# A change to a kernel

A Trainium2 kernel in raw Bass. Each change is traced through the code before it is run; then its result is given, and at the end why.

## The inputs

From the reference program:

~~~python
D_MODEL = 1024
BATCH = 1
SEQ = 512
DEPTH = 1
DEC_BATCH = 1
DEC_SEQ = 256
PAST_LEN = 128
A_HEADS = 4
A_HD = 64
A_VD = 2 * A_HD
A_ROT = A_HD // 4
A_THETA = 500000.0
Q_BLOCK = 128
R_HEADS = 4
R_DK = 64
R_DV = 2 * R_DK
R_CHUNK = 128
R_THETA = 10000.0
N_GROUPS = 4
EXPERTS_PER_GROUP = 8
N_EXPERTS = N_GROUPS * EXPERTS_PER_GROUP
TOP_K = 2
D_EXPERT = 512
EXPERT_BLOCK = 256
EPS = 1e-6
A_QK_W = A_HEADS * 2 * A_HD
A_V_W = A_HEADS * A_VD
R_QK_W = R_HEADS * R_DK
R_V_W = R_HEADS * R_DV
IN_WIDTHS = (A_QK_W, A_QK_W, A_V_W, R_QK_W, R_QK_W, R_V_W, R_V_W, D_MODEL, D_MODEL)
D_IN = sum(IN_WIDTHS)
kernel_name = 'hybrid_diffattn_retention_hmoe'
_drawn_inputs = setup_inputs
def setup_inputs(seed: int = 0) -> dict:
    key = jax.random.key(seed)
    ks = jax.random.split(key, 24)
    f32 = jnp.float32
    def nrm(k, shape, scale):
        return jax.random.normal(k, shape, f32) * scale
    base_decay = jnp.log(-jnp.log1p(-(2.0 ** (-5.0 - jnp.arange(R_HEADS, dtype=f32)))))
    return {
        'x_prompt': nrm(ks[0], (BATCH, SEQ, D_MODEL), 1.0),
        'x_sample': nrm(ks[1], (DEC_BATCH, DEC_SEQ, D_MODEL), 1.0),
        'attn_norm_g': 1.0 + nrm(ks[2], (DEPTH, D_MODEL), 0.02),
        'w_in': nrm(ks[3], (DEPTH, D_MODEL, D_IN), D_MODEL ** -0.5),
        'lam_q1': nrm(ks[4], (DEPTH, A_HD), 0.1),
        'lam_k1': nrm(ks[5], (DEPTH, A_HD), 0.1),
        'lam_q2': nrm(ks[6], (DEPTH, A_HD), 0.1),
        'lam_k2': nrm(ks[7], (DEPTH, A_HD), 0.1),
        'subln_g': 1.0 + nrm(ks[8], (DEPTH, A_VD), 0.02),
        'ret_decay_f': base_decay[None, :] + nrm(ks[9], (DEPTH, R_HEADS), 0.05),
        'ret_decay_b': base_decay[None, :] + nrm(ks[10], (DEPTH, R_HEADS), 0.05),
        'w_pa': nrm(ks[11], (DEPTH, A_V_W, D_MODEL), A_V_W ** -0.5),
        'w_pb': nrm(ks[12], (DEPTH, R_V_W, D_MODEL), R_V_W ** -0.5),
        'w_out': nrm(ks[13], (DEPTH, D_MODEL, D_MODEL), D_MODEL ** -0.5),
        'ffn_norm_g': 1.0 + nrm(ks[14], (DEPTH, D_MODEL), 0.02),
        'w_rg': nrm(ks[15], (DEPTH, D_MODEL, N_GROUPS), D_MODEL ** -0.5),
        'b_rg': nrm(ks[16], (DEPTH, N_GROUPS), 0.01),
        'w_re': nrm(ks[17], (DEPTH, N_GROUPS, D_MODEL, EXPERTS_PER_GROUP), D_MODEL ** -0.5),
        'b_re': nrm(ks[18], (DEPTH, N_GROUPS, EXPERTS_PER_GROUP), 0.01),
        'w1': nrm(ks[19], (DEPTH, N_EXPERTS, D_MODEL, D_EXPERT), D_MODEL ** -0.5),
        'w3': nrm(ks[20], (DEPTH, N_EXPERTS, D_MODEL, D_EXPERT), D_MODEL ** -0.5),
        'w2': nrm(ks[21], (DEPTH, N_EXPERTS, D_EXPERT, D_MODEL), D_EXPERT ** -0.5),
        'final_norm_g': 1.0 + nrm(ks[22], (D_MODEL,), 0.02),
    }
def setup_inputs(seed=0):
    import zlib
    import numpy as np
    out = dict(_drawn_inputs(seed))
    spreads = {}
    factors = {'subln_g': 2.948,
     'b_rg': 15.713,
     'b_re': 7.74,
     'final_norm_g': 22.544,
     'ffn_norm_g': 2.703}
    for name, (base, spread) in spreads.items():
        noise = np.random.default_rng([zlib.crc32(name.encode()), seed]).standard_normal(out[name].shape)
        drawn = base * np.exp(spread * noise) if base else spread * noise
        out[name] = jnp.asarray(drawn.astype(out[name].dtype))
    for name, factor in factors.items():
        out[name] = (out[name] * factor).astype(out[name].dtype)
    return out
~~~

## The kernel

This version passes the check below. Parts that the changes do not touch are left out, as marked.

~~~python
from contextlib import ExitStack
import concourse.bass as bass
from concourse import mybir
F32 = mybir.dt.float32
F32R = mybir.dt.float32r
I32 = mybir.dt.int32
U32 = mybir.dt.uint32
ALU = mybir.AluOpType
ACT = mybir.ActivationFunctionType
AX = mybir.AxisListType
P = 128
D = 1024
KC = D // P
SEQS = (512, 256)
T = sum(SEQS)
NT = T // P
H = 4
HD = 64
VD = 128
D_IN = 5120
NCH = D_IN // 512
C_Q, C_V, C_R, C_VR, C_GR, C_GA, C_GB = 0, 1024, 1536, 2048, 2560, 3072, 4096
NG, EPG = 4, 8
NE = NG * EPG
FF = 512
CAP = 64
MAXB = T // CAP
NOV = (2 * T) // (CAP + 1)
NB = NE + NOV
CODES = 1024
RING = 3
EW = 12288
EPS = 1e-6
LAM_INIT = 0.8 - 0.6
KB = 1024
RELW = 7 * P
PIECE = 2048
RAWS = 6
HLS = 4
ZP = 2 * NCH
PP = 8
PRE = ZP + PP
P_HI = (3, 0, 1, 2)
P_LO = (0, 1, 2, 3)
# ... lines 45 to 51 left out
NCST = _n
# ... lines 53 to 55 left out
    def put(name, v):
        a, b = _c[name]
        t[:, a:b] = v
# ... lines 59 to 79 left out
def hybrid_layer(nc, A):
    ctx = ExitStack()
    base = (nc.sbuf_base + 63) // 64 * 64
    RAW_O, HL_O, D_O, E_O = 0, 48 * KB, 112 * KB, 160 * KB
    def at(name, off, shape, dt=F32):
        return nc.alloc_sbuf_tensor_at(name, shape, dt, offset=base + off)
# ... lines 86 to 95 left out
    CST_O = E_O
    cst = at("cst", CST_O, [P, NCST])
    W_O = CST_O + (NCST * 4 + 63) // 64 * 64
    off = [W_O]
    def small(name, shape, dt=F32):
        n = 4
        for s in shape[1:]:
            n *= s
        t = at(name, off[0], shape, dt)
        off[0] += (n + 31) // 32 * 32
        return t
# ... lines 107 to 129 left out
    F_O = off[0]
    FREE = 212800 - F_O
# ... lines 132 to 182 left out
    REL_O = CST_O + _c["rel"][0] * 4
# ... lines 184 to 197 left out
    ps = [ctx.enter_context(nc.psum_tensor(f"ps{i}", [P, 512], F32)) for i in range(8)]
    def C(name):
        a, b = _c[name]
        return cst[:, a:b]
    ident = C("ident")
    z_d = nc.dram_tensor("z_scratch", [T, D_IN], F32, kind="Internal").ap()
    xn_d = nc.dram_tensor("xn_scratch", [T, 2, D], F32, kind="Internal").ap()
    xn_halves = xn_d.rearrange("t k (h n) -> (t k h) n", h=2)
    x2_d = nc.dram_tensor("x2_scratch", [T, D], F32, kind="Internal").ap()
    y_d = nc.dram_tensor("y_scratch", [T, 2, D], F32, kind="Internal").ap()
    y_halves = y_d.rearrange("t k (h n) -> (t k h) n", h=2)
    def sem(name):
        return ctx.enter_context(nc.semaphore(name))
    with ctx:
        s_cst = sem("s_cst")
        s_par = sem("s_par")
        s_x = [sem(f"s_xt{t}") for t in range(NT)]
        s_raw = [sem(f"s_raw{s}") for s in range(RAWS)]
        s_hi = sem("s_hi")
        s_lo = sem("s_lo")
        s_pe = sem("s_pe")
        s_sq = sem("s_sq")
        s_dv = sem("s_dv")
        s_rstd1 = sem("s_rstd1")
        s_xs = sem("s_xs")
        s_nT = sem("s_nT")
        s_nth = sem("s_nth")
        s_ntc = sem("s_ntc")
        s_ntl = sem("s_ntl")
        s_zmm = sem("s_zmm")
        s_zev = sem("s_zev")
        s_zst = [sem(f"s_zst{s}") for s in range(4)]
        s_zlq = [sem(f"s_zlq{s}") for s in range(2)]
        s_zlv = [sem(f"s_zlv{s}") for s in range(2)]
        s_decay = sem("s_decay")
        s_lame = sem("s_lame")
        s_warg = sem("s_warg")
        s_wexp = sem("s_wexp")
        s_gsub = sem("s_gsub")
        s_rotv = sem("s_rotv")
        s_rotp = sem("s_rotp")
        s_pl = sem("s_pl")
        s_osq = sem("s_osq")
        s_sg = sem("s_sg")
        s_silu = sem("s_silu")
        s_rstd2 = sem("s_rstd2")
        s_ony = sem("s_ony")
        s_qT = sem("s_qT")
        s_qTc = sem("s_qTc")
        s_sc = sem("s_sc")
        s_sc0 = sem("s_sc0")
        s_mx = sem("s_mx")
        s_ex = sem("s_ex")
        s_a = sem("s_a")
        s_aT = sem("s_aT")
        s_aTc = sem("s_aTc")
        s_o = sem("s_o")
        s_oc = sem("s_oc")
        s_rs = sem("s_rs")
        s_rm = sem("s_rm")
        s_ry = sem("s_ry")
        s_ryc = sem("s_ryc")
        s_on = sem("s_on")
        s_oT = sem("s_oT")
        s_oTh = sem("s_oTh")
        s_oTl = sem("s_oTl")
        s_gl = [sem(f"s_gl{s}") for s in range(2)]
        s_gs = sem("s_gs")
        s_pm = sem("s_pm")
        s_mgd = sem("s_mgd")
        s_mT = sem("s_mT")
        s_mTh = sem("s_mTh")
        s_mTl = sem("s_mTl")
        s_xr = sem("s_xr")
        s_w = sem("s_w")
        s_x2 = sem("s_x2")
        s_x2s = [sem(f"s_x2s{s}") for s in range(3)]
        s_x2l = sem("s_x2l")
        s_rp = sem("s_rp")
        s_wrg = sem("s_wrg")
        s_ini = sem("s_ini")
        s_sq2 = sem("s_sq2")
        s_rr = sem("s_rr")
        s_rst = [sem(f"s_rst{s}") for s in range(2)]
        s_rTm = sem("s_rTm")
        s_rTc = sem("s_rTc")
        s_lg = sem("s_lg")
        s_rx = sem("s_rx")
        s_re = sem("s_re")
        s_Ab = sem("s_Ab")
        s_rk = sem("s_rk")
        s_bc = sem("s_bc")
        s_br = sem("s_br")
        s_tb = sem("s_tb")
        s_tbm = sem("s_tbm")
        s_ic = sem("s_ic")
        s_nb = sem("s_nb")
        s_sgm = sem("s_sgm")
        s_w1 = [sem(f"s_w1{s}") for s in range(RING)]
        s_w3 = [sem(f"s_w3{s}") for s in range(RING)]
        s_w2 = [sem(f"s_w2{s}") for s in range(RING)]
        s_c13 = sem("s_c13")
        s_cw2 = sem("s_cw2")
        s_ga = sem("s_ga")
        s_gb = sem("s_gb")
        s_gc = sem("s_gc")
        s_gx = sem("s_gx")
        s_idx = sem("s_idx")
        s_tx = sem("s_tx")
        s_xt = sem("s_xt")
        s_13 = sem("s_13")
        s_sge = sem("s_sge")
        s_hm = sem("s_hm")
        s_hh = sem("s_hh")
        s_hT = sem("s_hT")
        s_hTc = sem("s_hTc")
        s_y = sem("s_y")
        s_yc = sem("s_yc")
        s_ys = sem("s_ys")
        s_md = sem("s_md")
        s_zr = sem("s_zr")
        s_is = sem("s_is")
        s_ids = sem("s_ids")
        s_g1 = [sem(f"s_g1{t}") for t in range(NT)]
        s_c2 = sem("s_c2")
        s_sq3 = sem("s_sq3")
        s_yl = sem("s_yl")
        s_gf = sem("s_gf")
        s_out = sem("s_out")
        block = ctx.enter_context(nc.Block())
        x_tiles = [A["x_prompt"][0, t * P:(t + 1) * P, :] for t in range(4)] + \
                  [A["x_sample"][0, t * P:(t + 1) * P, :] for t in range(2)]
        o_tiles = [A["y_prompt"][0, t * P:(t + 1) * P, :] for t in range(4)] + \
                  [A["y_sample"][0, t * P:(t + 1) * P, :] for t in range(2)]
        w_in = A["w_in"][0].rearrange("(p c) n -> p c n", c=KC)
        w_out = A["w_out"][0].rearrange("(p c) n -> p c n", c=KC)
        w_pab = [A[n][0].rearrange("(h p) n -> p h n", p=P) for n in ("w_pa", "w_pb")]
        e_w = [A[n][0].rearrange("e (h p c) f -> e p h (c f)", h=2, p=P) for n in ("w1", "w3", "w2")]
        O_BANK = ((2, 3, 2, 3), (5, 7, 4, 6))
        def expert_of(eng, b):
            return eng.value_load(served[0:1, bass.ds(b, 1)], min_val=0, max_val=NE)
        SEQ_T0 = (0, 4)
        SEQ_NT = (4, 2)
        ITS = [(s, h, qt) for s in range(2) for h in range(H) for qt in range(SEQ_NT[s])]
        def rotary(eng, link, v, half, cs, sn, tmp):
            groups = v.shape[1]
            x1, x2_ = v[:, :, 0:half], v[:, :, half:2 * half]
            cb, sb = (a.unsqueeze(1).to_broadcast([P, groups, half]) for a in (cs, sn))
            r = [tmp[:, k, :].rearrange("p (g d) -> p g d", d=half) for k in range(4)]
            eng.tensor_tensor(r[0], x1, cb, ALU.mult)
            eng.tensor_tensor(r[1], x2_, sb, ALU.mult)
            eng.tensor_tensor(r[2], x2_, cb, ALU.mult)
            link(eng.tensor_tensor(r[3], x1, sb, ALU.mult))
            eng.tensor_tensor(x1, r[0], r[1], ALU.subtract)
            link(eng.tensor_tensor(x2_, r[2], r[3], ALU.add))
        @block.sync
        def _(sp):
            for t in range(2):
                sp.dma_start(xin[:, t, :], x_tiles[t]).then_inc(s_x[t], 16)
            sp.dma_start(cst[:, :], A["consts"]).then_inc(s_cst, 16)
            sp.dma_start(gn1[:, :], A["attn_norm_g"][0].rearrange("(p c) -> p c", c=KC)).then_inc(s_par, 16)
            sp.dma_start(gsub[:, :], A["subln_g"][0].rearrange("(p c) -> p c", c=1)).then_inc(s_par, 16)
            sp.dma_start(decay[:, 0:4], A["ret_decay_f"].partition_broadcast(P)[:, 0, :]).then_inc(s_par, 16)
            sp.dma_start(decay[:, 4:8], A["ret_decay_b"].partition_broadcast(P)[:, 0, :]).then_inc(s_par, 16)
            for k, n in enumerate(("lam_q1", "lam_k1", "lam_q2", "lam_k2")):
                sp.dma_start(lamr[:, k, :], A[n].partition_broadcast(P)[:, 0, :]).then_inc(s_par, 16)
            def z_piece(i, j):
                c = bass.ds(i * 1024 + (j // 2) * 512, 512)
                sp.dma_start(raw[j][:, :].rearrange("p (c n) -> p c n", n=512),
                             w_in[:, 4 * (j % 2):4 * (j % 2) + 4, c]).then_inc(s_raw[j], 16)
            z_piece(0, 0)
            for t in range(2, NT):
                sp.dma_start(xin[:, t, :], x_tiles[t]).then_inc(s_x[t], 16)
                if t == 3:
                    z_piece(0, 1)
            z_piece(0, 2)
            z_piece(0, 3)
            def z_pieces(i):
                for j in range(4):
                    sp.wait_ge(s_lo, 4 * i + (j - 3))
                    z_piece(i, j)
            with sp.Fori(1, NCH // 2 - 1) as i:
                z_pieces(i)
            def z_rows(s, dst, c0, n, done):
                t0, nt = SEQ_T0[s], SEQ_NT[s]
                rows = z_d[t0 * P:(t0 + nt) * P, :].rearrange("(t p) n -> p t n", p=P)
                sp.dma_start(dst[s][:, :, :], rows[:, :, c0:c0 + n]).then_inc(done[s], 16)
            for k in range(4):
                sp.wait_ge(s_zst[k], 16 * 6 * NT // 4)
            z_rows(0, zqk, C_Q, 1024, s_zlq)
            z_rows(0, zr, C_R, 512, s_zlq)
            z_pieces(NCH // 2 - 1)
            sp.wait_ge(s_zmm, NCH * NT)
            z_rows(0, zv, C_V, 512, s_zlv)
            z_rows(0, zvr, C_VR, 512, s_zlv)
            z_rows(0, zgr, C_GR, 512, s_zlv)
            sp.wait_ge(s_lo, ZP)
            z_rows(1, zqk, C_Q, 1024, s_zlq)
            z_rows(1, zr, C_R, 512, s_zlq)
            z_rows(1, zv, C_V, 512, s_zlv)
            z_rows(1, zvr, C_VR, 512, s_zlv)
            z_rows(1, zgr, C_GR, 512, s_zlv)
            def p_piece(p):
                slot = (3 + p) % RAWS
                dst = raw[slot][:, :].rearrange("p (c n) -> p c n", n=512)
                if p < 4:
                    src = w_pab[p % 2][:, :, (p // 2) * 512:(p // 2) * 512 + 512]
                else:
                    q = p - 4
                    src = w_out[:, 4 * (q % 2):4 * (q % 2) + 4, (q // 2) * 512:(q // 2) * 512 + 512]
                sp.dma_start(dst, src).then_inc(s_raw[slot], 16)
            def gate_half(k):
                m, t = k // NT, k % NT
                if k >= 2:
                    sp.wait_ge(s_mgd, k - 1)
                rows = z_d[t * P:(t + 1) * P, C_GA:C_GA + 2 * D].rearrange("p (b n) -> p b n", b=2)
                sp.dma_start(gat[k % 2][:, :, :], rows[:, :, m * 512:(m + 1) * 512]).then_inc(s_gl[k % 2], 16)
# ... lines 415 to 442 left out
            def weight(x, slot, k, done):
                c = slot * EW + k * 2 * PIECE
                sp.dma_start(rawe[:, c:c + 2 * PIECE].rearrange("p (h n) -> p h n", h=2),
                             e_w[k][bass.ds(x, 1)][0]).then_inc(done[slot], 16)
            def expert(p, x, slot=None):
                held = not isinstance(p, int) or p >= RING
                slot = p % RING if slot is None else slot
                if held:
                    sp.wait_ge(s_c13, 2 * p - (2 * RING - 2))
                weight(x, slot, 0, s_w1)
                weight(x, slot, 1, s_w3)
                if held:
                    sp.wait_ge(s_cw2, p - (RING - 1))
                weight(x, slot, 2, s_w2)
            def x2_out(t):
                sp.dma_start(x2_d[t * P:(t + 1) * P, :], x2[t % 3][:, :]).then_inc(s_x2s[t % 3], 16)
# ... lines 459 to 477 left out
            with sp.Fori(0, 2) as i:
                for q in range(12):
                    expert(12 * i + (8 + q), 3 * i + (EPG * (q % NG) + 2 + q // NG), (8 + q) % RING)
            sp.wait_ge(s_c13, 2 * NE - 4)
            sp.wait_ge(s_cw2, NE - 2)
            for s in range(3):
# ... lines 484 to 494 left out
        def _(pe):
            def split_mm(out, ah, al, bh, bl, first, last):
                pe.matmul(out, ah, bh, start=first, stop=False)
                pe.matmul(out, ah, bl, start=False, stop=False)
                return pe.matmul(out, al, bh, start=False, stop=last)
# ... lines 500 to 540 left out
            def to_columns(s):
                for g in range(12):
                    G = 12 * s + g
# ... lines 544 to 551 left out
            def outputs_to_columns(s, b, h):
                O = 8 * s + 4 * b + h
# ... lines 554 to 569 left out
            def attend(s, i0):
                nt = SEQ_NT[s]
                S = nt * P
# ... lines 573 to 586 left out
                def ret_scores(n):
                    _, h, kt = ITS[n]
                    rows = slice((h % 2) * HD, (h % 2 + 1) * HD)
                    if n >= 1:
                        pe.wait_ge(s_rm, n)
                    pe.matmul(ps[6][:, 0:S], rqkT[rows, 1, h // 2, kt * P:(kt + 1) * P],
                              rqkT[rows, 0, h // 2, 0:S], start=True, stop=True).then_inc(s_rs, 1)
# ... lines 594 to 652 left out
                    pe.wait_ge(s_oTl, 16)
                if n >= 4:
                    pe.wait_ge(s_pm, n - 3)
                if t == 0:
                    pe.wait_ge(s_lo, ZP + m + 1)
                for h in range(H):
                    mm = split_mm(ps[n % 4][:, :], oTh[m % 2][:, h, t * P:(t + 1) * P],
                                  oTl[m % 2][:, h, t * P:(t + 1) * P], whi[P_HI[m]][:, h * 512:(h + 1) * 512],
                                  wlo[P_LO[m]][:, h * 512:(h + 1) * 512], h == 0, h == H - 1)
                mm.then_inc(s_gs, 1)
            def merged_to_columns(t):
                pe.wait_ge(s_mgd, NT + t + 1)
                for j in range(2):
                    n = 2 * t + j
                    if n >= 2:
                        pe.wait_ge(s_mTl, n - 1)
                    for c in range(4):
                        mm = pe.transpose(ps[4 + n % 2][:, c * P:(c + 1) * P], mg[:, t, 4 * j + c::KC], ident)
                    mm.then_inc(s_mT, 1)
            def route_columns(t):
                pe.wait_ge(s_x2, 2 * t + 2)
                if t >= 1:
                    pe.wait_ge(s_rTc, 2 * t)
                for j in range(2):
                    for c in range(4):
                        mm = pe.transpose(ps[j][:, c * P:(c + 1) * P], x2[t % 3][:, 4 * j + c::KC], ident)
                    mm.then_inc(s_rTm, 1)
            def logits(t):
                pe.wait_ge(s_rTc, 2 * t + 2)
                if t == 0:
                    pe.wait_ge(s_wrg, 1)
                if t >= 1:
                    pe.wait_ge(s_rx, t)
                for c in range(KC):
                    mm = pe.matmul(ps[2][:, 0:NG + NE], rT[:, c, :], wrt[:, c, :],
                                   start=(c == 0), stop=(c == KC - 1))
                mm.then_inc(s_lg, 1)
            merged_to_columns(0)
            for t in range(NT):
                if t + 1 < NT:
                    merged_to_columns(t + 1)
                pe.wait_ge(s_mTl, 2 * t + 2)
                for n in range(2):
                    if t >= 1:
                        pe.wait_ge(s_x2, 2 * t + n - 1)
                    for j in range(2):
                        p = 2 * n + j
                        if t == 0:
                            pe.wait_ge(s_lo, ZP + 4 + p + 1)
                        for k in range(4):
                            c = 4 * j + k
                            mm = split_mm(ps[6 + n][:, :], mTh[t % 2][:, c, :], mTl[t % 2][:, c, :],
                                          whi[P_HI[p]][:, k * 512:(k + 1) * 512],
                                          wlo[P_LO[p]][:, k * 512:(k + 1) * 512],
                                          c == 0, c == KC - 1)
                        if t == NT - 1 and j == 0:
                            mm.then_inc(s_pe, 1)
                        if t >= 1 and n == 1 and j == 0:
                            logits(t - 1)
                    mm.then_inc(s_w, 1)
                    if t >= 1 and n == 0:
                        route_columns(t - 1)
            route_columns(NT - 1)
            picked = Ab[:, :, :].rearrange("p t e -> p (t e)")
            def count(a, b, first, last):
                pe.matmul(ps[3][:, a * NE:b * NE], C("tri"), picked[:, a * NE:b * NE],
                          start=first, stop=False, skip_group_check=True)
                for u in range(1, NT + 1 - a):
                    w = min(b, NT + 1 - u)
                    mm = pe.matmul(ps[3][:, (a + u) * NE:(w + u) * NE], C("ones"), picked[:, a * NE:w * NE],
                                   start=False, stop=(last and u == NT - a), skip_group_check=True)
                return mm
            pe.wait_ge(s_Ab, 1)
            count(0, NT - 2, True, False)
            logits(NT - 1)
            pe.wait_ge(s_Ab, 2)
            count(NT - 2, NT, False, True).then_inc(s_rk, 1)
            for q in range(2 * NT):
                pe.wait_ge(s_tb, q + 1)
                pe.matmul(ps[4][:, 0:NB + 1], Rt[:, q % NT, :], Bt[:, q, :],
                          start=(q == 0), stop=(q == 2 * NT - 1)).then_inc(s_tbm, 1)
                if q == NT + 2:
                    pe.wait_ge(s_bc, 1)
                    pe.matmul(ps[5][0:1, 0:P], bcol[:, 0:1], ident, start=True, stop=True).then_inc(s_br, 1)
            pe.wait_ge(s_nb, 1)
            nb = pe.value_load(nbi[0:1, 0:1], min_val=NE, max_val=NB)
            def rows_to_columns(b):
                pe.wait_ge(s_gx, 16 * b + 16)
                for c in range(4):
                    mm = pe.transpose(ps[2][:, c * P:(c + 1) * P], xg[:, c::4], ident)
                mm.then_inc(s_tx, 1)
            def up(b):
                pe.wait_ge(s_xt, b + 1)
                for h in range(2):
                    pe.wait_ge((s_ga, s_gb)[h], b + 1)
                    for c in range(4):
                        for u in range(2):
                            mm = pe.matmul(ps[0][u * CAP:(u + 1) * CAP, :], xT[:, c, h * CAP:(h + 1) * CAP],
                                           cur13[h][:, :, c * 512 + u * 256:c * 512 + u * 256 + 256],
                                           start=(h == 0 and c == 0), stop=(h == 1 and c == 3))
                mm.then_inc(s_13, 1)
            def hidden_to_columns(b):
                pe.wait_ge(s_hh, b + 2)
                for k in range(2):
                    mm = pe.transpose(ps[1][:, k * P:(k + 1) * P], hh[:, k::2], ident)
                mm.then_inc(s_hT, 1)
            LAST_W2 = (NE - 1) % RING * EW + 4 * PIECE
            def down(b, last=False):
                pe.wait_ge(s_hTc, b + 1)
                if last:
                    pe.wait_ge(s_w2[(NE - 1) % RING], 16 * (NE // RING + 1))
                else:
                    pe.wait_ge(s_gc, b + 1)
                pe.wait_ge(s_yc, b + 1)
                for h in range(2):
                    for k in range(2):
                        for u in range(2):
                            c = h * PIECE + k * D + u * 512
                            w2 = rawe[:, LAST_W2 + c:LAST_W2 + c + 512] if last else cur2[:, c:c + 512]
                            mm = pe.matmul(ps[6][u * CAP:(u + 1) * CAP, :], hT[:, k, h * CAP:(h + 1) * CAP],
                                           w2, start=(h == 0 and k == 0), stop=(h == 1 and k == 1))
                mm.then_inc(s_y, 1)
            rows_to_columns(0)
            up(0)
            rows_to_columns(1)
            hidden_to_columns(0)
            with pe.Fori(1, nb) as b:
                up(b)
                rows_to_columns(b + 1)
                down(b - 1)
                hidden_to_columns(b)
            down(nb - 1, last=True)
        @block.scalar
        def _(act):
            def hi_piece(slot_raw, use, slot, freed=None):
                act.wait_ge(s_raw[slot_raw], 16 * use)
                if freed is not None:
                    act.wait_ge(*freed)
                act.activation(ehi[slot][:, :], raw[slot_raw][:, :], ACT.Copy).then_inc(s_hi, 1)
            act.wait_ge(s_lame, 1)
            act.activation(lamv[:, 2:4], lamv[:, 0:2], ACT.Exp).then_inc(s_lame, 1)
            act.activation(decay[:, :], decay[:, :], ACT.Exp).then_inc(s_decay, 1)
            def square_row(t):
                act.wait_ge(s_x[t], 16)
                if t:
                    act.wait_ge(s_sq, t - 1)
                act.activation(sqx[0][:, :], xin[:, t, :], ACT.Square, accum_out=ssq[:, t:t + 1]).then_inc(s_sq, 1)
            def scale_row(t):
                act.mul(xin[:, t, :], xin[:, t, :], rstd[:, t:t + 1]).then_inc(s_xs, 1)
            def input_hi(t):
                for n in (2 * t, 2 * t + 1):
                    act.wait_ge(s_ntc, n + 1)
                    act.activation(xTh[:, 4 * (n % 2):4 * (n % 2) + 4, t * P:(t + 1) * P],
                                   junk[:, (n % 2) * 512:(n % 2 + 1) * 512].rearrange("p (c k) -> p c k", k=P),
                                   ACT.Copy).then_inc(s_nth, 1)
            square_row(0)
            act.wait_ge(s_rstd1, 1)
            scale_row(0)
            scale_row(1)
            hi_piece(0, 1, 0)
            square_row(2)
            square_row(3)
            input_hi(0)
            hi_piece(1, 1, 1)
            square_row(4)
            square_row(5)
            input_hi(1)
            act.wait_ge(s_rstd1, 2)
            scale_row(2)
            scale_row(3)
            input_hi(2)
            scale_row(4)
            input_hi(3)
            scale_row(5)
            input_hi(4)
            input_hi(5)
            def z_out(i, m, t):
                n = 12 * i + 6 * m + t
                k = (6 * m + t) % 4
                act.wait_ge(s_zmm, n + 1)
                if not (isinstance(i, int) and i == 0 and 6 * m + t < 4):
                    act.wait_ge(s_zst[k], 48 * i + 16 * ((6 * m + t) // 4))
                act.activation(zst[k][:, :], ps[k][:, :], ACT.Copy).then_inc(s_zev, 1)
            def z_step(i, last=False):
                first = isinstance(i, int) and i == 0
                for m in range(2):
                    for t in range(NT):
                        z_out(i, m, t)
                        if t in (0, 2):
                            j = t // 2
                            if m == 0:
                                hi_piece(2 + j, i + 1, 2 + j,
                                         None if first else (s_zmm, 12 * i) if j else (s_pe, 2 * i))
                            elif not last:
                                hi_piece(j, i + 2, j, (s_zmm, 12 * i + 6) if j else (s_pe, 2 * i + 1))
            z_step(0)
            with act.Fori(1, NCH // 2 - 1) as i:
                z_step(i)
            act.wait_ge(s_warg, 1)
            act.activation(wdec[:, :, :], wdec[:, :, :], ACT.Exp).then_inc(s_wexp, 1)
            z_step(NCH // 2 - 1, last=True)
            act.wait_ge(s_gsub, 1)
            def columns_out(s):
                S = SEQ_NT[s] * P
                for g in range(12):
                    act.wait_ge(s_qT, 12 * s + g + 1)
                    if s == 0 and g == 0:
                        act.wait_ge(s_zmm, NCH * NT)
                    dst = qkT[:, g // 4, g % 4, 0:S] if g < 8 else rqkT[:, (g - 8) // 2, g % 2, 0:S]
                    act.activation(dst, ps[4 + 2 * (g % 2)][:, 0:S], ACT.Copy).then_inc(s_qTc, 1)
            n_sq = [0]
            def square(src, col):
                q = n_sq[0]
                n_sq[0] += 1
                if q >= 4:
                    act.wait_ge(s_osq, q - 3)
                act.activation(sqj[:, q % 4, :], src, ACT.Square, accum_out=ssq[:, col:col + 1]).then_inc(s_osq, 1)
            def attend(s, i0):
                nt = SEQ_NT[s]
                S = nt * P
# ... lines 873 to 883 left out
                def squares(n):
                    _, h, qt = ITS[n]
                    act.wait_ge(s_oc, n + 1)
                    square(oun[s][:, qt, h * VD:(h + 1) * VD], 4 * qt + h)
                    if qt == nt - 1:
                        act.wait_ge(s_ryc, 4 * s + h + 1)
                        for t in range(nt):
                            square(yun[s][:, t, h * VD:(h + 1) * VD], 4 * nt + 4 * t + h)
# ... lines 892 to 915 left out
            def normalise(s, h):
                if h == 0:
                    act.wait_ge(s_rstd2, s + 1)
                nt = SEQ_NT[s]
                for t in range(nt):
                    v = oun[s][:, t, h * VD:(h + 1) * VD]
                    o = act.mul(v, v, rstd[:, 4 * t + h:4 * t + h + 1])
                o.then_inc(s_on, 1)
            def columns_hi(s, q):
                b, h = q // H, q % H
                act.wait_ge(s_oT, 8 * s + q + 1)
                cols = slice(SEQ_T0[s] * P, (SEQ_T0[s] + SEQ_NT[s]) * P)
                act.activation(oTh[b][:, h, cols], ps[O_BANK[s][h]][:, 0:SEQ_NT[s] * P], ACT.Copy,
                               scale=gsub[:, 0:1] if b == 0 else 1.0).then_inc(s_oTh, 1)
# ... lines 930 to 934 left out
            def gate(k):
                act.wait_ge(s_gl[k % 2], 16 * (k // 2 + 1))
                act.activation(gat[k % 2][:, :, :], gat[k % 2][:, :, :], ACT.Sigmoid).then_inc(s_sgm, 1)
            def merge_hi(p):
                hi_piece((3 + p) % RAWS, (6, 1, 1, 6, 6, 6, 7, 2)[p], P_HI[p % 4],
                         (s_gs, (p // 2 - 1) * 2 * NT - (p + 1) % 2) if p >= 4 else None)
# ... lines 941 to 958 left out
            def merged_hi(t):
                for j in range(2):
                    n = 2 * t + j
                    act.wait_ge(s_mT, n + 1)
                    if t >= 2:
                        act.wait_ge(s_w, 2 * (t - 1))
                    act.activation(mTh[t % 2][:, 4 * j:4 * j + 4, :].rearrange("p c k -> p (c k)"),
                                   ps[4 + n % 2][:, :], ACT.Copy).then_inc(s_mTh, 1)
            def route_copy(t):
                for j in range(2):
                    act.wait_ge(s_rTm, 2 * t + j + 1)
                    if t >= 1:
                        act.wait_ge(s_lg, t)
                    act.activation(rT[:, 4 * j:4 * j + 4, :].rearrange("p c k -> p (c k)"),
                                   ps[j][:, :], ACT.Copy).then_inc(s_rTc, 1)
# ... lines 974 to 986 left out
            def first_up(h):
                act.activation(cur13[h][:, :, :], rawe[:, 0:4 * PIECE].rearrange("p (k n) -> p k n", k=2)
                               [:, :, h * PIECE:(h + 1) * PIECE], ACT.Copy).then_inc(s_c13, 1)
            act.wait_ge(s_w1[0], 16)
            act.wait_ge(s_w3[0], 16)
# ... lines 992 to 1002 left out
            act.activation(v6[:, 3, :], v6[:, 2, :], ACT.Exp).then_inc(s_re, 1)
            act.wait_ge(s_c13, 1)
            act.sem_inc(s_ga, 1)
            act.wait_ge(s_cw2, 1)
# ... lines 1007 to 1009 left out
            nb = act.value_load(nbi[0:1, 0:1], min_val=NE, max_val=NB)
            act.wait_ge(s_c13, 2)
            act.sem_inc(s_gb, 1)
            def gate_half_of_hidden(b):
                act.wait_ge(s_13, b + 1)
                act.wait_ge(s_hh, b + 1)
                act.activation(sg[:, :], ps[0][:, 0:256], ACT.Sigmoid).then_inc(s_sge, 1)
            def hidden_out(b):
                act.wait_ge(s_hT, b + 2)
                act.activation(hT[:, :, :].rearrange("p k n -> p (k n)"), ps[1][:, 0:256], ACT.Copy).then_inc(s_hTc, 1)
            def rows_out(b):
                act.wait_ge(s_y, b + 1)
                if not (isinstance(b, int) and b == 0):
                    act.wait_ge(s_ys, 16 * b)
                act.activation(ystage[:, :], ps[6][:, :], ACT.Copy).then_inc(s_yc, 1)
# ... lines 1025 to 1053 left out
        def _(dve):
            n_link = [0]
            def link(ins):
                n_link[0] += 1
                ins.then_inc(s_dv, 1)
                dve.wait_ge(s_dv, n_link[0])
            def lo_piece(slot_raw, slot, q, slot_hi=None):
                dve.wait_ge(s_hi, q)
                hi = ehi[slot if slot_hi is None else slot_hi]
                dve.tensor_tensor(elo[slot][:, :], raw[slot_raw][:, :], hi[:, :].bitcast(F32),
                                  ALU.subtract).then_inc(s_lo, 1)
            def rsqrt(c0, c1, n_mean, link):
                v, y, a = ssq[:, c0:c1], rstd[:, c0:c1], rs_a[:, c0:c1]
                link(dve.tensor_scalar(v, v, 1.0 / n_mean, EPS, ALU.mult, ALU.add))
                link(dve.tensor_scalar(y.bitcast(I32), v.bitcast(I32), -0.5, float(0x5f3759df), ALU.mult, ALU.add))
                for _ in range(3):
                    link(dve.scalar_tensor_tensor(out=a, in0=y, scalar=-0.5, in1=y, op0=ALU.mult, op1=ALU.mult))
                    link(dve.tensor_tensor(a, a, v, ALU.mult))
                    link(dve.scalar_tensor_tensor(out=y, in0=a, scalar=1.5, in1=y, op0=ALU.add, op1=ALU.mult))
            def rsqrt_column(c, n_mean):
                v, y, a, h = ssq[:, c:c + 1], rstd[:, c:c + 1], rs_a[:, c:c + 1], rs_a[:, 16 + c:17 + c]
                dve.tensor_scalar(h, v, -0.5 / n_mean, -0.5 * EPS, ALU.mult, ALU.add)
                link(dve.tensor_scalar(v, v, 1.0 / n_mean, EPS, ALU.mult, ALU.add))
                link(dve.tensor_scalar(y.bitcast(I32), v.bitcast(I32), -0.5, float(0x5f3759df), ALU.mult, ALU.add))
                for _ in range(3):
                    link(dve.scalar_tensor_tensor(out=a, in0=y, scalar=y, in1=h, op0=ALU.mult, op1=ALU.mult))
                    link(dve.scalar_tensor_tensor(out=y, in0=a, scalar=1.5, in1=y, op0=ALU.add, op1=ALU.mult))
# ... lines 1081 to 1099 left out
            def half_columns(n):
                return junk[:, n % 2 * 512:(n % 2 + 1) * 512].rearrange("p (c k) -> p c k", k=P)
            def input_gain(n):
                dve.wait_ge(s_nT, n + 1)
                if n >= 2:
                    dve.wait_ge(s_ntl, n - 1)
                    dve.wait_ge(s_nth, n - 1)
                dve.tensor_tensor(half_columns(n), ps[4 + n % 4][:, :].rearrange("p (c k) -> p c k", k=P),
                                  gn1[:, 4 * (n % 2):4 * (n % 2) + 4].unsqueeze(2).to_broadcast([P, 4, P]),
                                  ALU.mult).then_inc(s_ntc, 1)
            def input_columns(t):
                input_gain(2 * t)
                input_gain(2 * t + 1)
                for n in (2 * t, 2 * t + 1):
                    dve.wait_ge(s_nth, n + 1)
                    sl = (slice(None), slice(4 * (n % 2), 4 * (n % 2) + 4), slice(t * P, (t + 1) * P))
                    dve.tensor_tensor(xTl[sl], half_columns(n), xTh[sl].bitcast(F32), ALU.subtract).then_inc(s_ntl, 1)
# ... lines 1117 to 1127 left out
            def z_lo(i):
                for j in range(4):
                    lo_piece(j, j, 4 * i + (j + 1))
# ... lines 1131 to 1147 left out
            def attend(s, i0):
                nt = SEQ_NT[s]
                S = nt * P
# ... lines 1151 to 1173 left out
                def decayed(n):
                    _, h, kt = ITS[n]
                    dve.wait_ge(s_rs, n + 1)
                    if n >= 2:
                        dve.wait_ge(s_ry, n - 1)
                    dve.scalar_tensor_tensor(out=smk[n % 2][:, 0:S], in0=ps[6][:, 0:S], scalar=HD ** -0.5,
                                             in1=wdec[:, h, (3 - kt) * P:(3 - kt) * P + S],
                                             op0=ALU.mult, op1=ALU.mult).then_inc(s_rm, 1)
# ... lines 1182 to 1208 left out
            def norms(s):
                w = 8 * SEQ_NT[s]
                dve.wait_ge(s_osq, w if s == 0 else 32 + w)
                rsqrt(0, w, VD, link)
                dve.sem_inc(s_rstd2, 1)
# ... lines 1214 to 1224 left out
            def columns_lo(s, q):
                b, h = q // H, q % H
                dve.wait_ge(s_oTh, 8 * s + q + 1)
                cols = slice(SEQ_T0[s] * P, (SEQ_T0[s] + SEQ_NT[s]) * P)
                dve.scalar_tensor_tensor(out=oTl[b][:, h, cols], in0=ps[O_BANK[s][h]][:, 0:SEQ_NT[s] * P],
                                         scalar=gsub[:, 0:1] if b == 0 else 1.0,
                                         in1=oTh[b][:, h, cols].bitcast(F32),
                                         op0=ALU.mult, op1=ALU.subtract).then_inc(s_oTl, 1)
            def merge_lo(p):
                lo_piece((3 + p) % RAWS, P_LO[p % 4], ZP + p + 1, P_HI[p % 4])
# ... lines 1235 to 1272 left out
            def merged_lo(t):
                for j in range(2):
                    n = 2 * t + j
                    dve.wait_ge(s_mTh, n + 1)
                    dve.tensor_tensor(mTl[t % 2][:, 4 * j:4 * j + 4, :].rearrange("p c k -> p (c k)"),
                                      ps[4 + n % 2][:, :],
                                      mTh[t % 2][:, 4 * j:4 * j + 4, :].rearrange("p c k -> p (c k)").bitcast(F32),
                                      ALU.subtract).then_inc(s_mTl, 1)
            def route_logits(t):
                dve.wait_ge(s_lg, t + 1)
                dve.scalar_tensor_tensor(out=lg[:, t, :], in0=ps[2][:, 0:NG + NE], scalar=rstd[:, t:t + 1],
                                         in1=brt[:, :], op0=ALU.mult, op1=ALU.add).then_inc(s_rx, 1)
# ... lines 1285 to 1289 left out
                def b4(v):
                    return v.unsqueeze(2).to_broadcast([P, nt, NG])
                def b32(v):
                    return v.unsqueeze(2).to_broadcast([P, nt, NE])
# ... lines 1294 to 1307 left out
                def pick(out, top):
                    vals, t = sel[:, a:b, :], t1[:, a:b, :]
                    link(dve.tensor_reduce(top, vals, AX.X, ALU.max))
                    link(dve.tensor_tensor(t, vals, b32(top), ALU.is_equal))
                    link(dve.tensor_tensor(t, t, C("erank").unsqueeze(1).to_broadcast([P, nt, NE]), ALU.mult))
                    link(dve.tensor_reduce(v[:, 4, :], t, AX.X, ALU.max))
                    link(dve.tensor_tensor(out, t, b32(v[:, 4, :]), ALU.is_equal))
                pick(A12[:, 0, a:b, :], v[:, 5, :])
                link(dve.scalar_tensor_tensor(out=sel[:, a:b, :], in0=A12[:, 0, a:b, :], scalar=-BIG, in1=sel[:, a:b, :],
                                              op0=ALU.mult, op1=ALU.add))
                pick(A12[:, 1, a:b, :], v[:, 6, :])
                dve.tensor_tensor(Ab[:, a:b, :], A12[:, 0, a:b, :], A12[:, 1, a:b, :], ALU.add).then_inc(s_Ab, 1)
            BIG = 1.0e30
            for t in range(NT):
                if t + 1 < NT:
                    merged_lo(t + 1)
                else:
                    choose(0, NT - 2)
                dve.wait_ge(s_xr, 16 * (t + 1))
                for n in range(2):
                    dve.wait_ge(s_w, 2 * t + n + 1)
                    if t >= 3 and n == 0:
                        dve.wait_ge(s_rTm, 2 * (t - 2))
                        dve.wait_ge(s_x2s[t % 3], 16)
                    dve.tensor_tensor(x2[t % 3][:, n * 512:(n + 1) * 512], ps[6 + n][:, :],
                                      xres[:, n * 512:(n + 1) * 512], ALU.add).then_inc(s_x2, 1)
                dve.wait_ge(s_sq2, t + 1)
                rsqrt_column(t, D)
                if t == 0:
                    dve.wait_ge(s_rp, 16 * 4)
                dve.scalar_tensor_tensor(out=rrow[t % 2][:, :], in0=x2[t % 3][:, :], scalar=rstd[:, t:t + 1],
                                         in1=g2[:, :], op0=ALU.mult, op1=ALU.mult).then_inc(s_rr, 1)
                if t >= 1:
                    route_logits(t - 1)
            route_logits(NT - 1)
            choose(NT - 2, NT)
            dve.memset(zero[:, :], 0.0).then_inc(s_ini, 1)
            dve.wait_ge(s_ini, 1)
            link(dve.tensor_tensor(v6[:, 2, :], v6[:, 6, :], v6[:, 5, :], ALU.subtract))
            dve.sem_inc(s_re, 1)
            dve.wait_ge(s_rk, 1)
            cnt = ps[3][:, NT * NE:(NT + 1) * NE]
            link(dve.tensor_scalar(wint[:, :], cnt, float(CAP - 1), None, ALU.add))
            link(dve.tensor_scalar(wint[:, :], wint[:, :], 6, None, ALU.logical_shift_right))
            link(dve.tensor_scalar(wide[:, :], wint[:, :], 1.0, float(CAP), ALU.max, ALU.mult))
            link(dve.tensor_tensor_scan(ends[:, :], wide[:, :], zero[:, :], 0.0, ALU.add, ALU.add))
            link(dve.tensor_tensor(first[:, :], ends[:, :], wide[:, :], ALU.subtract))
            rank = ps[3][:, 0:NT * NE].rearrange("p (t e) -> p t e", e=NE)
            link(dve.tensor_tensor(t1[:, :, :], rank, first[:, :].unsqueeze(1).to_broadcast([P, NT, NE]), ALU.add))
            link(dve.tensor_tensor(t2[:, :, :, :], A12[:, :, :, :],
                                   t1[:, :, :].unsqueeze(1).to_broadcast([P, 2, NT, NE]), ALU.mult))
            link(dve.tensor_reduce(slotf[:, :, :], t2[:, :, :, :], AX.X, ALU.add))
            link(dve.tensor_copy(sloti[:, :, :], slotf[:, :, :]))
            dve.tensor_scalar(bp[:, 0, :, :], sloti[:, :, :], 6, None, ALU.logical_shift_right)
            link(dve.tensor_scalar(bp[:, 1, :, :], sloti[:, :, :], CAP - 1, None, ALU.bitwise_and))
            link(dve.tensor_copy(sbf[:, :, :, :], bp[:, :, :, :]))
            def one_hot(q):
                k, t = q // NT, q % NT
                if q >= NT:
                    dve.wait_ge(s_tbm, q - NT + 1)
                dve.tensor_scalar(Rt[:, t, :].rearrange("p (h n) -> p h n", h=2),
                                  C("iota")[:, 0:CAP].unsqueeze(1).to_broadcast([P, 2, CAP]), sbf[:, 1, k, t:t + 1], None, ALU.is_equal)
                dve.tensor_scalar(Bt[:, q, :], C("iota")[:, 0:NB + 1], sbf[:, 0, k, t:t + 1],
                                  C("code")[:, q:q + 1], ALU.is_equal, ALU.mult).then_inc(s_tb, 1)
            for q in range(NT):
                one_hot(q)
            here = C("tok")[:, 0:1]
            link(dve.scalar_tensor_tensor(out=last_row[:, :], in0=here.to_broadcast([P, NE]), scalar=float(CAP),
                                          in1=first[:, :], op0=ALU.mult, op1=ALU.subtract))
            link(dve.tensor_scalar(t2[:, 0, 0, :], last_row[:, :], 0.0, None, ALU.is_ge))
            link(dve.tensor_reduce(bcol[:, 2:3], t2[:, 0, 0, :], AX.X, ALU.add))
            dve.tensor_scalar(bcol[:, 0:1], bcol[:, 2:3], -1.0, None, ALU.add).then_inc(s_bc, 1)
            for q in range(NT, 2 * NT):
                one_hot(q)
            dve.tensor_scalar(nbi[:, 1:2], ends[0:1, NE - 1:NE], 1.0 / CAP, -1.0, ALU.mult, ALU.add)
            dve.tensor_scalar(nbi[:, 0:1], ends[0:1, NE - 1:NE], 1.0 / CAP, None, ALU.mult)
            dve.wait_ge(s_br, 1)
            dve.tensor_copy(served[:, :], ps[5][0:1, 0:NB + 1])
            dve.wait_ge(s_tbm, 2 * NT)
            dve.tensor_scalar(idxt[:, :], ps[4][:, 0:NB + 1], -2.0, C("half"), ALU.mult, ALU.add).then_inc(s_nb, 1)
            dve.wait_ge(s_re, 3)
            link(dve.tensor_reduce(v6[:, 7, :], gq[:, 1, :, :], AX.X, ALU.add))
            link(dve.tensor_scalar(v6[:, 8, :], v6[:, 3, :], 1.0, None, ALU.add))
            link(dve.tensor_tensor(v6[:, 7, :], v6[:, 7, :], v6[:, 8, :], ALU.mult))
            link(dve.reciprocal(gates[:, 0, :], v6[:, 7, :]))
            link(dve.tensor_tensor(gates[:, 1, :], gates[:, 0, :], v6[:, 3, :], ALU.mult))
            nb = dve.value_load(nbi[0:1, 0:1], min_val=NE, max_val=NB)
            def columns_of_rows(b):
                dve.wait_ge(s_tx, b + 1)
                if not isinstance(b, int):
                    dve.wait_ge(s_13, b)
                dve.tensor_copy(xT[:, :, :].rearrange("p c k -> p (c k)"), ps[2][:, :]).then_inc(s_xt, 1)
            def hidden(b):
                dve.wait_ge(s_sge, b + 1)
                dve.wait_ge(s_hT, b + 1)
                dve.tensor_tensor(hh[:, :], ps[0][:, 0:256], sg[:, :], ALU.mult).then_inc(s_hm, 1)
                dve.wait_ge(s_hm, b + 1)
                dve.tensor_tensor(hh[:, :], ps[0][:, 256:512], hh[:, :], ALU.mult).then_inc(s_hh, 1)
            def next_up(b):
                e, e1 = expert_of(dve, b), expert_of(dve, b + 1)
                columns_of_rows(b + 1)
                hidden(b)
                with dve.If(e1 > e):
                    for k in (s_w1, s_w3):
                        dve.wait_ge(k[0], 16 * (e1 // 3) + 16)
                        dve.wait_ge(k[1], 16 * ((e1 + 2) // 3))
                        dve.wait_ge(k[2], 16 * ((e1 + 1) // 3) + 16)
                    pair = rawe[:, bass.ds((e1 % RING) * EW, 4 * PIECE)].rearrange("p (k n) -> p k n", k=2)
                    for h in range(2):
                        dve.tensor_copy(cur13[h][:, :, :], pair[:, :, h * PIECE:(h + 1) * PIECE]).then_inc(s_c13, 1)
                dve.wait_ge(s_c13, 2 * e1 + 1)
                dve.sem_inc(s_ga, 1)
                dve.wait_ge(s_c13, 2 * e1 + 2)
                dve.sem_inc(s_gb, 1)
            dve.sem_inc(s_hh, 1)
            dve.sem_inc(s_hT, 1)
            columns_of_rows(0)
            with dve.Fori(0, nb - 1) as b:
                next_up(b)
            hidden(nb - 1)
            def last_norm(a, b):
                dve.wait_ge(s_sq3, b)
                rsqrt(a, b, D, link)
            def combine(t):
                dve.wait_ge(s_g1[t], 16)
                link(dve.scalar_tensor_tensor(out=x2t[:, t, :], in0=ya[t][:, 0, :], scalar=gates[:, 0, t:t + 1],
                                              in1=x2t[:, t, :], op0=ALU.mult, op1=ALU.add))
                dve.scalar_tensor_tensor(out=x2t[:, t, :], in0=ya[t][:, 1, :], scalar=gates[:, 1, t:t + 1],
                                         in1=x2t[:, t, :], op0=ALU.mult, op1=ALU.add).then_inc(s_c2, 1)
            dve.wait_ge(s_x2l, 16)
            def final(t):
                dve.scalar_tensor_tensor(out=yo[t][:, :], in0=x2t[:, t, :], scalar=rstd[:, t:t + 1],
                                         in1=gf[:, :], op0=ALU.mult, op1=ALU.mult).then_inc(s_yl, 1)
            dve.wait_ge(s_gf, 16)
            for t in range(4):
                combine(t)
            last_norm(0, 3)
            combine(4)
            final(0)
            combine(5)
            final(1)
            final(2)
            last_norm(3, NT)
            for t in range(3, NT):
                final(t)
        @block.gpsimd
        def _(pool):
            def z_store(i, u):
                pool.wait_ge(s_zev, 12 * i + (u + 1))
                pool.dma_start(z_d[(u % 6) * P:(u % 6 + 1) * P, bass.ds(i * 1024 + (u // 6) * 512, 512)],
                               zst[u % 4][:, :]).then_inc(s_zst[u % 4], 16)
            with pool.Fori(0, NCH // 2) as i:
                for u in range(12):
                    z_store(i, u)
            n_link = [0]
            def link(ins):
                n_link[0] += 1
                ins.then_inc(s_pl, 1)
                pool.wait_ge(s_pl, n_link[0])
            def rotary_r(s, t):
                for k in range(2):
                    rotary(pool, link, zr[s][:, t, k * 256:(k + 1) * 256].rearrange("p (g d) -> p g d", d=HD), 32,
                           C("cosR")[:, t * 32:(t + 1) * 32], C("sinR")[:, t * 32:(t + 1) * 32], rt_p)
            def silu_steps(s):
                pool.wait_ge(s_sg, s + 1)
                pool.tensor_tensor(silu[s][:, :, :], silu[s][:, :, :], zgr[s][:, :, :], ALU.mult).then_inc(s_silu, 1)
            silu_steps(0)
            pool.wait_ge(s_zlq[1], 32)
            pool.wait_ge(s_warg, 1)
            for t in range(2):
                rotary(pool, link, zqk[1][:, t, :].rearrange("p (g d) -> p g d", d=HD), 8,
                       C("cosA")[:, t * 8:(t + 1) * 8], C("sinA")[:, t * 8:(t + 1) * 8], rt_p)
                rotary_r(1, t)
            pool.sem_inc(s_rotp, 1)
            silu_steps(1)
            pool.wait_ge(s_hi, ZP + 1)
            pool.tensor_tensor(elo[P_LO[0]][:, :], raw[3][:, :], ehi[P_HI[0]][:, :].bitcast(F32),
                               ALU.subtract).then_inc(s_lo, 1)
            pool.wait_ge(s_rp, 16 * 4)
            pool.tensor_tensor(wrt[:, :, :], wrt[:, :, :], gcol[:, :].unsqueeze(2).to_broadcast([P, KC, NG + NE]),
                               ALU.mult).then_inc(s_wrg, 1)
            for t in range(NT):
                pool.wait_ge(s_rr, t + 1)
                pool.dma_start(xn_d[t * P:(t + 1) * P, :, :], rrow[t % 2][:, :].unsqueeze(1).to_broadcast([P, 2, D])).then_inc(s_rst[t % 2], 16)
            for k in range(2):
                pool.wait_ge(s_rst[k], 16 * NT // 2)
            pool.wait_ge(s_rr, NT)
            pool.sem_inc(s_is, 1)
            pool.memset(xg[:, :], 0.0).then_inc(s_zr, 1)
            pool.wait_ge(s_zr, 1)
            pool.wait_ge(s_nb, 1)
            pool.sem_inc(s_idx, 1)
            def gather(b):
                if isinstance(b, int) and b < 2:
                    index = idxt[:, b:b + 1]
                else:
                    pool.tensor_copy(idxb[:, :], idxt[:, bass.ds(b, 1)]).then_inc(s_ic, 1)
                    pool.wait_ge(s_ic, b - 1)
                    pool.sem_inc(s_idx, 1)
                    index = idxb[:, 0:1]
                pool.indirect_dma_start(out=xg[:, :], out_offset=None, in_=xn_halves,
                                        in_offset=bass.IndirectOffsetOnAxis(ap=index, axis=0),
                                        bounds_check=4 * T - 1, oob_is_err=False).then_inc(s_gx, 16)
            def store(b):
                pool.wait_ge(s_yc, b + 2)
                pool.tensor_copy(idxs[:, :], idxt[:, bass.ds(b, 1)]).then_inc(s_is, 1)
                pool.wait_ge(s_is, b + 2)
                pool.sem_inc(s_ids, 1)
                pool.indirect_dma_start(out=y_halves,
                                        out_offset=bass.IndirectOffsetOnAxis(ap=idxs[:, 0:1], axis=0),
                                        in_=ystage[:, :], in_offset=None,
                                        bounds_check=4 * T - 1, oob_is_err=False).then_inc(s_ys, 16)
# ... lines 1520 to 1536 left out
_INS = ['x_prompt', 'x_sample', 'attn_norm_g', 'w_in', 'lam_q1', 'lam_k1', 'lam_q2', 'lam_k2', 'subln_g',
        'ret_decay_f', 'ret_decay_b', 'w_pa', 'w_pb', 'w_out', 'ffn_norm_g',
        'w1', 'w3', 'w2', 'final_norm_g']
_OUTS = [('y_prompt', (1, 512, D)), ('y_sample', (1, 256, D))]
def kernel(**inputs):
# ... lines 1542 to 1552 left out
    for name in _INS + list(laid):
        a = laid[name] if name in laid else _np.ascontiguousarray(inputs[name])
        arrays[f"in_{name}"] = a
        aps[name] = nc.dram_tensor(f"in_{name}", a.shape, _mybir.dt.from_np(a.dtype), kind="ExternalInput").ap()
    for name, shape in _OUTS:
        aps[name] = nc.dram_tensor(f"out_{name}", shape, _mybir.dt.float32, kind="ExternalOutput").ap()
# ... lines 1559 to 1562 left out
~~~

## The check

Each version is built for the chip and then run in the instruction-level simulator with its race detector on. The run must end, and the outputs must be finite and agree with the reference within bounds. A version can fail by a data race, a semaphore race, a deadlock, NaN or inf, wrong values, a read of memory that it has not written, or a refusal by the build. The simulator fills memory that was never written with NaN and refuses most reads of bytes that still belong to an earlier tile.

## Change 1, to the kernel above

~~~diff
--- before.py
+++ after.py
@@ -306,6 +306,7 @@
         s_tx = sem("s_tx")
         s_xt = sem("s_xt")
         s_13 = sem("s_13")
+        s_13a = sem("s_13a")
         s_sge = sem("s_sge")
         s_hm = sem("s_hm")
         s_hh = sem("s_hh")
@@ -750,7 +751,7 @@
                             mm = pe.matmul(ps[0][u * CAP:(u + 1) * CAP, :], xT[:, c, h * CAP:(h + 1) * CAP],
                                            cur13[h][:, :, c * 512 + u * 256:c * 512 + u * 256 + 256],
                                            start=(h == 0 and c == 0), stop=(h == 1 and c == 3))
-                mm.then_inc(s_13, 1)
+                    mm.then_inc((s_13a, s_13)[h], 1)
             def hidden_to_columns(b):
                 pe.wait_ge(s_hh, b + 2)
                 for k in range(2):
@@ -1405,8 +1406,6 @@
                 dve.tensor_tensor(hh[:, :], ps[0][:, 256:512], hh[:, :], ALU.mult).then_inc(s_hh, 1)
             def next_up(b):
                 e, e1 = expert_of(dve, b), expert_of(dve, b + 1)
-                columns_of_rows(b + 1)
-                hidden(b)
                 with dve.If(e1 > e):
                     for k in (s_w1, s_w3):
                         dve.wait_ge(k[0], 16 * (e1 // 3) + 16)
@@ -1414,7 +1413,10 @@
                         dve.wait_ge(k[2], 16 * ((e1 + 1) // 3) + 16)
                     pair = rawe[:, bass.ds((e1 % RING) * EW, 4 * PIECE)].rearrange("p (k n) -> p k n", k=2)
                     for h in range(2):
+                        dve.wait_ge((s_13a, s_13)[h], b + 1)
                         dve.tensor_copy(cur13[h][:, :, :], pair[:, :, h * PIECE:(h + 1) * PIECE]).then_inc(s_c13, 1)
+                columns_of_rows(b + 1)
+                hidden(b)
                 dve.wait_ge(s_c13, 2 * e1 + 1)
                 dve.sem_inc(s_ga, 1)
                 dve.wait_ge(s_c13, 2 * e1 + 2)
~~~

### Trace

1. Hunks, in order.
   - Hunk 1 adds one semaphore, `s_13a`.
   - Hunk 2, PE `up`: `mm.then_inc(s_13, 1)` becomes `mm.then_inc((s_13a, s_13)[h], 1)` inside the `h` loop. It touches the reads of `cur13[h]` and `xT`, and bank `ps[0]`.
   - Hunk 3, DVE `next_up`: `columns_of_rows(b + 1)` and `hidden(b)` leave their place before the `If`.
   - Hunk 4: each `cur13[h]` copy gains `dve.wait_ge((s_13a, s_13)[h], b + 1)`, and the two removed calls reappear after the `If`, before the `s_c13` waits.

2. Semaphore space. Counting the printed names with their lists gives 145 before the change: 103 through `s_sgm`, 9 for the weight rings, 22 from `s_c13` to `s_ids`, 6 for `s_g1` and 5 more. With `s_13a` the total is 146, and the Trainium skill's overview gives 256 per core. Room remains.

3. Does each `up` raise each semaphore once? The `then_inc` sits under `for h`, after the `c` and `u` loops. For h=0, `mm` is the matmul with c=3, u=1 and raises `s_13a`; for h=1 it is the final matmul and raises `s_13`. After `up(b)` both stand at b+1, and after `up(nb-1)` at nb. The other users, `act.wait_ge(s_13, b + 1)` and `dve.wait_ge(s_13, b)`, still see one increment per block at the group's end.

4. Does `s_13a` cover all readers of `cur13[0]`? The h=0 pass issues eight matmuls reading `cur13[0]`, and h=1 reads only `cur13[1]`. The Trainium skill's TensorE page says matmuls start and complete in program order, and here the increment is attached to the eighth one. Its `stop=False` does not matter to an operand read. The new wait therefore protects `cur13[0]`.

5. The removed calls carried waits ahead of the copies: `s_tx >= b+2`, `s_13 >= b+1`, `s_sge >= b+1`, `s_hT >= b+1`, `s_hm`. For the overwrite of `cur13`, only `s_13` mattered.
   - b=0: the copies wait for `s_13a >= 1` and `s_13 >= 1`, both from static `up(0)`.
   - b=10: both need 11, from `up(10)`.
   - b=nb-2: both need nb-1, from `up(nb-2)`.
   None is off by one. ACT's `first_up` writes of `cur13` precede `up(0)` through `s_ga` and `s_gb`, so they are also ordered.

6. Can DVE now wait on something that needs the moved work? At trip b it needs `up(b)`, which waits for `s_xt >= b+1`, `s_ga >= b+1` and `s_gb >= b+1`. For b=0 these come from `columns_of_rows(0)` and ACT's two incs. For b=10 they come from `next_up(9)`. Before `up(b)`, PE runs `hidden_to_columns(b-1)`, needing `s_hh >= b+1`: the initial 1 plus b hiddens gives b+1. The old `columns_of_rows(b + 1)` already waited for `s_13 >= b+1`, so no cycle arises there.

7. Can the weight waits block before `hidden(b)`? Loading expert e1 needs `s_c13 >= 2*e1 - 4`, while DVE has copied up to e1-1, giving 2*e1. The queue must also pass expert e1-1's `s_cw2 >= e1 - 3`, the w2 copy of expert e1-4. `ALU.max` with 1.0 in `wide` gives every expert a block, so expert e1-4 lies at block b-3 or earlier, far behind block b. The w2 copy code and the first eight loads are left out; nothing printed links them to `hidden(b)`. The `k[2]` term `16 * ((e1 + 1) // 3) + 16` asks one load more than experts up to e1 supply, so one further increment on slot 2 must sit in the omitted sync lines. The passing run needs it too, and the move cannot remove it.

8. Does an earlier `s_c13` free raw slots too soon? `s_c13` is attached to the copies. Once e1 is copied it is 2*e1+2, and load p=e1+3 waits for exactly 2p-4 = 2*e1+2. The source has been read by then.

9. May `up(b+1)` overwrite `ps[0]` while `hidden(b)` reads it? PE first runs `hidden_to_columns(b)`, whose `pe.wait_ge(s_hh, b + 2)` needs hidden(b)'s last instruction. ACT's sigmoid is before that through `s_sge`. Bank 0 is ordered.

10. xT: the moved copy still waits for `s_tx >= b+2` and `s_13 >= b+1`, even when the `If` is not taken. `hh` keeps `s_hT` and `s_hm`. `s_ga` and `s_gb` still follow waits of 2*e1+1 and 2*e1+2, so `up(b+1)` sees finished weights.

11. `e` and `e1` are loaded before the `If` as before; no new operand form or buffer appears.

12. Weighing: no fault found. The riskiest new access is the early overwrite of `cur13[0]` while `up(b)` still runs its second half; `dve.wait_ge((s_13a, s_13)[h], b + 1)` closes it. The remaining doubt is in the left-out w2 and load lines. The forecast is a pass.

Verdict before the run: it passes the check (chance of passing: 92 in 100).

### Result

The version failed with a semaphore race.

~~~text
SemaphoreRace: DVE (I-5354) increments semaphore 212:s_c13 from 2 to 3 and is not ordered after SP (I-361)'s wait for it >= 2, which can be met by Activation (I-3764) (incremented it to 2) and also by this update: on hardware the wait may pass after either.
~~~

## Trying a fix

SP's wait for `s_c13` >= 2 is that of `expert(3)`, since 2*3 - 4 = 2. It should count ACT's two `first_up` copies. DVE's update from 2 to 3 is the first `cur13[0]` copy, at e1 = 1. Before the change it followed `s_13` >= 1, hence all of `up(0)`, hence `s_gb`, which ACT raises only after `s_c13` >= 2. The hunk 4 wait takes `s_13a` for h=0. That needs only the h=0 matmuls and `s_ga`, raised after `s_c13` >= 1. So DVE's copy is ordered after neither ACT's second increment nor SP's wait. Step 5 wrongly kept only the buffer's readers. The repair can order DVE's first increment after both ACT increments. Later trips have this from the `2 * e1 + 2` wait, so one wait before the loop suffices and keeps `s_13a`.

~~~diff
--- before.py
+++ after.py
@@ -1425,4 +1425,5 @@
             dve.sem_inc(s_hT, 1)
             columns_of_rows(0)
+            dve.wait_ge(s_c13, 2)
             with dve.Fori(0, nb - 1) as b:
                 next_up(b)
~~~

Every DVE increment of `s_c13` now follows a wait that counted both ACT copies, so it cannot stand in for either at SP's wait. Deadlock is the new risk, but `columns_of_rows(0)` is already issued, and ACT passes `s_c13` >= 2 before its own block loop, as `up(0)` always required through `s_gb`. Later weight loads stay behind the copies. A second race in the left-out w2 lines remains possible, but seems unlikely. Chance of passing: 88 in 100.

The patched version passed the check.

The run confirms that one wait before DVE's block loop ends the race; it was not run on a chip. The wait cures the fault, and gives up only a copy of expert 1 that overlaps ACT's second `first_up`; the early `s_13a` copies stay. "That needs only the h=0 matmuls and `s_ga`" leaves out `pe.wait_ge(s_xt, b + 1)`.

## Why change 1 failed

For a wait for at least a count, an increment that it did not count is safe if ordered after the wait, or after the increments that it counted. The moved `columns_of_rows(b + 1)` supplied the latter through the whole of `up(0)`. By the code a chip could be harmed: if DVE's increment came first, SP could load expert 3 into slot 0 of `rawe` while ACT's second copy still reads it. That timing may be rare.

The trace in hindsight. Step 8 is wrong in its last sentence, "The source has been read by then", which fails at e1 = 0. It argued for a general e1 and took DVE as the sole incrementer. The printed `first_up` also ends in `.then_inc(s_c13, 1)`, so the first held load, p = 3 with threshold 2, had to be run by hand.

Step 5 is wrong in its choice of what to keep. "For the overwrite of `cur13`, only `s_13` mattered" looked at the bytes alone and ignored that the moved `s_13` wait also ordered the increments of `s_c13`. Its sentence on ACT's `first_up` writes holds for the bytes of each half, but DVE may now proceed after the first half of `up(0)`, which does not imply `s_gb`. Step 7's "DVE has copied up to e1-1, giving 2*e1" fails at e1 = 1, where those two counts are ACT's. Step 12's "no fault found" inherits these errors: the wait it names protects the bytes of `cur13[0]`, not the order of the increments of `s_c13`. Steps 3 and 4 hold.

To carry over. When a wait ahead of an instruction that raises a semaphore is moved or weakened, list every engine that increments that semaphore. For each wait that does not count this increment, check that the increment is still ordered after that wait or after the increments that it counts. Begin with the first handover between engines.
